# A change to a kernel

A Trainium2 kernel in raw Bass. Each change is traced through the code before it is run; then its result is given, and at the end why.

## The inputs

From the reference program:

~~~python
D_MODEL = 1024
BATCH = 1
SEQ = 512
DEPTH = 2
CTX_LEN = 256
GRID_W = 64
D_MIX = D_MODEL
W_ATTN = D_MIX // 4
W_FOURIER = D_MIX // 4
W_CONV = D_MIX // 4
W_POOL = D_MIX // 4
HEAD_DIM = 64
N_Q_HEADS = W_ATTN // HEAD_DIM
N_KV_HEADS = 2
Q_PER_KV = N_Q_HEADS // N_KV_HEADS
N_FOURIER_HEADS = 4
FOURIER_HEAD_DIM = W_FOURIER // N_FOURIER_HEADS
CONV_WIDTH = 31
POOL_WINDOWS = (2, 4, 8, 16)
POOL_GROUP = W_POOL // len(POOL_WINDOWS)
D_FF = -(-(8 * D_MODEL) // (3 * 256)) * 256
ROPE_THETA = 10000.0
Q_BLOCK = 128
EPS = 1e-6
ATTN_SCALE = HEAD_DIM ** -0.5
OFF_Q = 0
OFF_K = OFF_Q + N_Q_HEADS * HEAD_DIM
OFF_V = OFF_K + N_KV_HEADS * HEAD_DIM
OFF_F = OFF_V + N_KV_HEADS * HEAD_DIM
OFF_C = OFF_F + W_FOURIER
OFF_P = OFF_C + 2 * W_CONV
D_IN = OFF_P + W_POOL
RET_HEADS = 8
RET_DK = 64
RET_DV = 128
RET_CHUNK = 128
CONV_W = 1024
CONV_K = 3
MLA_HEADS = 8
MLA_NOPE = 128
MLA_ROPE = 64
MLA_DV = 128
Q_LORA = 384
KV_LORA = 256
ATTN_BLOCK = 128
ROPE_BASE = 10000.0
def setup_inputs(seed=0):
    out = dict(first_inputs(seed))
    for name, value in second_inputs(seed + 1).items():
        if name != "x":
            out[name + "_2"] = value
    return out
def setup_inputs(seed=0):
    import zlib
    import numpy as np
    out = dict(_drawn_inputs(seed))
    spreads = {}
    factors = {'g_norm1': 3.294,
     'q_norm_g': 8.0,
     'k_norm_g': 8.0,
     'conv_dw_b': 4.54,
     'conv_ln_g': 6.771,
     'conv_ln_b': 6.039,
     'pool_scale': 5.072,
     'post_norm_2': 3.716,
     'even_conv_b_2': 30.727,
     'ret_gn_2': 6.412,
     'q_a_norm_2': 8.0,
     'kv_a_norm_2': 4.925}
    for name, (base, spread) in spreads.items():
        noise = np.random.default_rng([zlib.crc32(name.encode()), seed]).standard_normal(out[name].shape)
        drawn = base * np.exp(spread * noise) if base else spread * noise
        out[name] = __import__('jax').numpy.asarray(drawn.astype(out[name].dtype))
    for name, factor in factors.items():
        out[name] = (out[name] * factor).astype(out[name].dtype)
    return out
~~~

## The kernel

This version passes the check below. Parts that the changes do not touch are left out, as marked.

~~~python
from contextlib import ExitStack
import numpy as np
import concourse.bass as bass
from concourse import mybir
F32 = mybir.dt.float32
F32R = mybir.dt.float32r
I32 = mybir.dt.int32
ALU = mybir.AluOpType
ACT = mybir.ActivationFunctionType
AX = mybir.AxisListType
P = 128
NX, NC = 512, 256
NT = NX + NC
DC = 8
# ... lines 15 to 21 left out
SEGS = [(0, NX), (NX, NC)]
GLU_AT = [HALO, NX + 3 * HALO]
GLU_W = NT + 4 * HALO
PP_AT = [POOLPAD, NX + 3 * POOLPAD]
PP_W = NT + 4 * POOLPAD
# ... lines 27 to 29 left out
def plan():
    gemms, used = [], {}
    j = 0
    for name, kc, n in (
        [x for l in range(2) for x in (
            (f"win{l}", 8, 13), (f"wout{l}", 8, 8),
# ... lines 36 to 45 left out
GEMM = {g.name: g for g in GEMMS}
# ... lines 47 to 60 left out
def _par_layout():
    at = 0
    for l in range(2):
        PAR[f"mod{l}"] = (at, 96)
# ... lines 65 to 84 left out
def wait(eng, sem, value):
    if isinstance(value, int) and value <= 0:
        return
    eng.wait_ge(sem, value)
def build_program(nc, d):
    stack = ExitStack()
    with stack:
# ... lines 92 to 95 left out
        def sb(name, width, dt=F32):
# ... lines 97 to 99 left out
        Xf = sb("resid", DC * NT)
        X = Xf[:, :].rearrange("p (c t) -> p c t", c=DC)
        xhi_t, xlo_t = sb("operand_hi", DC * NT, F32R), sb("operand_lo", DC * NT, F32R)
        XH = xhi_t[:, :].rearrange("p (c t) -> p c t", c=DC)
        XL = xlo_t[:, :].rearrange("p (c t) -> p c t", c=DC)
# ... lines 105 to 116 left out
        silu_c = at("silu_c", 2 * DC * P, F32, SBUF_END - 8 * DC * P)
        mod_half = [cosT, sinT]
        def pa(name):
            a, w = PAR[name]
            return par[:, a:a + w]
# ... lines 122 to 128 left out
        projf = sb("proj", 6 * NT)
        PR = projf[:, :].rearrange("p (c t) -> p c t", c=6)
        vtok = sb("vtok", NT)
        gluf = sb("glu", 2 * GLU_W)
        glu = gluf[:, :].rearrange("p (c t) -> p c t", c=2)
        accf = sb("conv_acc", 2 * NT)
# ... lines 135 to 144 left out
        W = [sb(f"work{s}", NT) for s in range(8)]
# ... lines 146 to 150 left out
        hhi_t, hlo_t = sb("hidden_hi", FH * NT, F32R), sb("hidden_lo", FH * NT, F32R)
        HH = hhi_t[:, :].rearrange("p (c t) -> p c t", c=FH)
        HL = hlo_t[:, :].rearrange("p (c t) -> p c t", c=FH)
        fsilu, fh = sb("ffn_silu", NT), sb("ffn_h", NT)
# ... lines 155 to 165 left out
        ce_c, ce_u, ce_y, ce_s, ce_z = (at(n, NX + 2, F32, zone + i * 2112) for i, n in enumerate(("ce_c", "ce_u", "ce_y", "ce_s", "ce_z")))
# ... lines 167 to 172 left out
        QR = X[:, :, NX:NT]
# ... lines 174 to 179 left out
        LKH, LKL = (at(f"latent_kv_{x}", 2 * NX, F32R, SBUF_END - 8 * DC * P + x_at * 4)[:, :].rearrange("p (c t) -> p c t", c=2)
# ... lines 181 to 186 left out
        assert max(endA, endB, endD) <= SBUF_END - 8 * DC * P
        def ps(name, width):
            return stack.enter_context(nc.psum_tensor(name, [P, width], F32))
        G = [ps("prod0", 1024), ps("prod1", 1024)]
        M0, M1, MM = ps("misc0", 1024), ps("misc1", 512), ps("misc2", 512)
        def sem(name):
            return stack.enter_context(nc.semaphore(name))
        raw_landed = [sem(f"raw_landed{s}") for s in range(RAW)]
        hi_ready, lo_ready = sem("hi_ready"), sem("lo_ready")
        panel_done = sem("panel_done")
        bank_free = [sem("bank_free0"), sem("bank_free1")]
        mod_step, shift_used, c_ready, c_landed = sem("mod_step"), sem("shift_used"), sem("c_ready"), sem("c_landed")
        shift_read = sem("shift_read")
        half_landed = [sem("half_landed0"), sem("half_landed1")]
        par_landed, x_landed, small_landed = sem("par_landed"), sem("x_landed"), sem("small_landed")
        rope_landed, out_landed = sem("rope_landed"), sem("out_landed")
# ... lines 203 to 209 stand in the diff
            sem("ft_ready"), sem("ft_copied"), [sem("dft_landed0"), sem("dft_landed1"), sem("dft_landed2")], sem("dft_used"), sem("fy_copied"))
        mp_ready, rb_ready, turned, turn_copied = sem("mp_ready"), sem("rb_ready"), sem("turned"), sem("turn_copied")
        qk_normed, rot_ready, rope_done = sem("qk_normed"), sem("rot_ready"), sem("rope_done")
        scores_ready, negmax_ready, exp_done = sem("scores_ready"), sem("negmax_ready"), sem("exp_done")
        probs_ready, probsT_ready, probsT_copied, pv_done = (
            sem("probs_ready"), sem("probsT_ready"), sem("probsT_copied"), sem("pv_done"))
        gated = sem("gated")
        ln_sum, ln_centered, ln_spread, ln_scaled, ln_act, pool_ready = (
            sem("ln_sum"), sem("ln_centered"), sem("ln_spread"), sem("ln_scaled"), sem("ln_act"), sem("pool_ready"))
        h_hi, h_lo = sem("h_hi"), sem("h_lo")
        decay_landed, ret_scores, ret_masked, ret_pv, ret_copied, ret_normed = (
            [sem("decay_landed0"), sem("decay_landed1")], sem("ret_scores"), sem("ret_masked"), sem("ret_pv"), sem("ret_copied"), sem("ret_normed"))
        ce_tick, trig = sem("ce_tick"), sem("trig")
        def where(g, i, u):
            jj = g.j0 + u
            shift = ring_shift(jj + 4 * i if isinstance(i, int) else jj + 4)
# ... lines 226 to 240 left out
        def tok(l):
            return (NT, SEGS) if l == 0 else (NX, SEGS[:1])
        def small_out(l, m):
            return M0 if m else G[1 - GEMM[f"wout{l}"].j0 % 2]
        def win_width(l, p):
            return NT if l == 0 or p in (6, 7, 8) else NX
        def units1(l):
            out = [(h, 128 * b, 0, NT) for h in range(4) for b in range(4)]
            if l == 0:
                out += [(h, NX + 128 * b, NX, NC) for h in range(4) for b in range(2)]
            return out
        def head_ends(units):
            ends, start = {}, 0
            for n, u in enumerate(units):
# ... lines 255 to 257 left out
            return ends
        units2 = [(h, 128 * b, 0, 128 * (b + 1)) for h in range(8) for b in range(4)]
        def mixer_steps(l):
            segs = range(len(tok(l)[1]))
            steps = ([("mean", 0, s) for s in segs] + [("square", 0, 0), ("sum", 0, 0)] + [("spread", 0, s) for s in segs]
                     + [("silu", 0, 0)] + [(kind, m, s) for kind in ("pointwise", "pool") for m in range(2) for s in segs])
            return {4 + k: step for k, step in enumerate(steps)}
        def op_order(units, steps):
            ends, order = head_ends(units), []
            for i in range(len(units)):
                if i - 1 in ends:
                    order.append(("end", i - 1))
                if i in steps and steps[i][0] in ("pointwise", "pool"):
                    order.append(("step", i))
# ... lines 272 to 277 stand in the diff
            sp.dma_start(silu_c[:, :], d["c"]).then_inc(c_landed, 16)
            sp.dma_start(par[:, :], d["par"]).then_inc(par_landed, 16)
            sp.dma_start(con[:, :], d["con"]).then_inc(par_landed, 16)
            def slot_of_mod(k):
                if k < MOD_DVE:
                    sp.wait_ge(shift_used, k + 1)
                else:
                    sp.wait_ge(mod_step, mods_done(k))
            def first_mod(r):
                return r // 2 + MOD_DVE * (1 - r % 2)
            def mod_panel(k):
                r = mod_ring(k)
                if MOD_FIRST <= k < MOD_FIRST + RAW:
                    wait(sp, lo_ready, JMOD - RAW + (k - MOD_FIRST) + 1)
                elif k < MOD_FIRST and r >= RAW:
                    slot_of_mod(first_mod(r - RAW))
                elif k >= MOD_FIRST:
                    slot_of_mod(k - RAW)
                sp.dma_start(raw[r % RAW][:, 0:DC * P], d["wmod"][k]).then_inc(raw_landed[r % RAW], 16)
            def panels(name, first=0, stop=None):
                g = GEMM[name]
                def body(i, u):
                    j, _, _, slot, _ = where(g, i, u)
                    p = 4 * i + u
                    if isinstance(p, int) and not first <= p < (stop or g.n):
                        return
                    if isinstance(j, int) and j < RAW:
                        slot_of_mod(first_mod(MOD_FIRST - RAW + j))
                    elif isinstance(j, int) and JMOD <= j < JMOD + RAW:
# ... lines 307 to 316 left out
            panels("win0")
            panels("wout0", 0, 2)
            for k in range(MOD_FIRST, MOD_ALL):
                mod_panel(k)
            panels("wout0", 2)
            for g in GEMMS[2:12]:
                panels(g.name)
            for g in GEMMS[12:]:
                panels(g.name)
            for c in range(DC):
                sp.wait_ge(resid_ready, DC + c + 1)
                sp.dma_start(d["out"][:, c, :], X[:, c, 0:NX]).then_inc(out_landed, 16)
            sp.wait_ge(out_landed, 16 * DC)
        @block.gpsimd
        def _(pool):
            for c in range(1, DC):
# ... lines 333 to 342 stand in the diff
                each_panel(pool, g, body)
        @block.tensor
        def _(pe):
            n = dict(sq=0, inst=0, op=0, rope=0, unit=0, turn=0, added=0, direct=0, spread=0)
            xh, xl = (lambda k: XH[:, k, :]), (lambda k: XL[:, k, :])
            def big(name, xh, xl, width, ready=0, after=None, ready_sem=operand_lo):
                g = GEMM[name]
                def body(i, u):
                    j, b, used, _, _ = where(g, i, u)
                    p = 4 * i + u
                    pe.wait_ge(lo_ready, j + 1)
                    wait(pe, bank_free[b], used)
                    first = isinstance(p, int) and p == 0
# ... lines 356 to 362 stand in the diff
                                mm = pe.matmul(G[b][:, t0:t0 + tn], w[b][:, k * P:(k + 1) * P], a[:, t0:t0 + tn],
                                               start=(k == 0 and q == 0), stop=(k == g.kc - 1 and q == 2))
                    mm.then_inc(panel_done, 1)
                    if after is not None:
                        after(p)
                each_panel(pe, g, body)
            def sum_squares(nchunks, width, sq_tiles, by_head=False, total=None):
                h, nb = (2, width // P) if by_head else (1, width // P)
                sel = co("half") if by_head else ones[:, 0:1]
                wait(pe, sd_ready, n["inst"])
                if total is not None:
                    n["added"] += DC - 1
                    pe.wait_ge(square_added, n["added"])
                for c in range(nchunks):
                    if total is None:
                        n["direct"] += 1
                        pe.wait_ge(sq_ready, n["direct"])
                    square = sq_tiles[n["sq"] % 2] if total is None else total
# ... lines 381 to 387 left out
            def spread_roots(width, sq_tiles, free=None):
                pe.wait_ge(rs_ready, n["spread"] + 1)
                if free is not None:
# ... lines 391 to 406 left out
            def small_product(l, weights, source, segs, kc, m):
                wait(pe, operand_lo, n["op"] - (1 if m else 0))
                o = small_out(l, m)
                for k in range(kc):
                    for s, (t0, tn) in enumerate(segs):
# ... lines 412 to 419 left out
            def attention(units, score, value, out, keys_tiles, steps={}, step=None):
                ends = head_ends(units)
                order = op_order(units, steps)
# ... lines 423 to 434 left out
                def weigh(i):
                    h, q0, k0, nk = units[i]
                    pe.wait_ge(probsT_copied, base + i + 1)
                    first = i == 0 or units[i - 1][0] != h
                    if first:
                        done = [e for e in sorted(ends) if e < i]
                        wait(pe, operand_lo, n["op"] + (order["end", done[-2]] + 1 if len(done) > 1 else 0))
# ... lines 442 to 459 left out
            for k in range(MOD_DVE):
                r = mod_ring(k)
                pe.wait_ge(raw_landed[r % RAW], 16 * (r // RAW + 1))
                for c in range(DC):
                    mm = pe.matmul(M0[:, 2 * k:2 * k + 2], raw[r % RAW][:, c * P:(c + 1) * P], silu_cp[:, 2 * c:2 * c + 2],
                                   start=(c == 0), stop=(c == DC - 1))
                mm.then_inc(shift_used, 1)
            for l in range(2):
                width, segs = tok(l)
                if l == 0:
                    rms(1, NT, W, free=lambda: pe.wait_ge(shift_read, 1), total=W[1])
                else:
                    rms(1, NT, W, total=fh)
                n["op"] += DC
                def qk_norm(p, l=l):
# ... lines 475 to 481 left out
                    if p == 11:
                        freed(pe, GEMM[f"win{l}"].j0 + 8)
                        turn(W[5], NT // P, lambda: None)
                big(f"win{l}", xh, xl, lambda p, l=l: win_width(l, p), ready=n["op"], after=qk_norm)
# ... lines 486 to 500 left out
                for tb in range(nb):
                    pe.wait_ge(ft_copied, fb + tb + 1)
                    pe.wait_ge(dft_landed[tb % 3], 16 * (2 * l + tb // 3 + 1))
                    t0, tn = SEGS[tb // 4]
# ... lines 505 to 512 left out
                for m in range(2):
                    small_product(l, lambda k, m: wf[:, k, m * P:(m + 1) * P], lambda k, s: PR[:, k, segs[s][0]:segs[s][0] + segs[s][1]],
                                  segs, 2, m)
                wait(pe, operand_lo, n["op"])
# ... lines 517 to 524 left out
                steps = mixer_steps(l)
                products = [i for i in steps if steps[i][0] in ("pointwise", "pool")]
                def mixer_step(i, order, l=l, segs=segs, steps=steps, products=products, width=width):
                    kind, m, s = steps[i]
                    t0, tn = segs[s]
                    done = 2 * l + s
                    if kind == "mean":
                        pe.wait_ge(conv_tick, CONV * (2 * len(segs)) + (CONV * 4 if l else 0))
# ... lines 533 to 537 left out
                    elif kind == "sum":
                        sum_squares(2, width, W[4:8])
                    elif kind == "spread":
# ... lines 541 to 545 left out
                        mm.then_inc(rb_ready if s == len(segs) - 1 else ln_spread, 1)
                        n["spread"] += s == len(segs) - 1
                    elif kind in ("pointwise", "pool"):
                        k = products.index(i)
                        if k:
                            pe.wait_ge(operand_lo, n["op"] + order["step", products[k - 1]] + 1)
# ... lines 552 to 560 left out
                attention(units1(l), score1,
# ... lines 562 to 564 left out
                wait(pe, operand_lo, n["op"])
                big(f"wout{l}", xh, xl, width, ready=n["op"])
                rms(1, width, W, total=W[1])
                n["op"] += DC
# ... lines 569 to 573 left out
            n["op"] += DC
# ... lines 575 to 582 left out
            big("ev", xh, xl, NX, ready=n["op"], after=ev_after)
# ... lines 584 to 595 left out
            for h in range(8):
# ... lines 597 to 601 left out
                for q, (jb, c0, cn) in enumerate(RET_AT):
# ... lines 603 to 613 left out
            big("eg", xh, xl, NX, ready=n["op"], after=lambda p: head_norm(p + 1))
# ... lines 615 to 620 left out
            rms(DC, NX, W, free=lambda: pe.wait_ge(resid_ready, DC))
            n["op"] += DC
            big("oin", xh, xl, NX, ready=n["op"])
            def latent_norm(p):
                if p in (0, 2):
                    sum_squares(3 - p // 2, NX, WL)
                elif p == 1:
                    spread_roots(NX, WL)
                elif p == 3:
                    spread_roots(NX, WL, lambda: pe.wait_ge(t_ready, 8 * DC + 3))
                elif p == 4:
                    freed(pe, GEMM["oin"].j0 + 5)
                    rotate(kr[:, 0:NX], co("perm2"))
            big("ogate", xh, xl, NX, ready=n["op"], after=latent_norm)
# ... lines 635 to 641 left out
            big("ok", kvh, kvl, NX, ready=n["op"], after=rotate_query)
            big("ov", kvh, kvl, NX, ready=n["op"],
                after=lambda p: turn_value("ov", GEMM["ov"].j0 + p - 1) if p else None)
# ... lines 645 to 658 left out
        def _(act):
# ... lines 660 to 667 left out
            def stage(name, evac=None, after=None):
                g = GEMM[name]
                def body(i, u):
                    j, b, _, _, _ = where(g, i, u)
                    act.wait_ge(panel_done, j + 1)
                    if evac is not None:
                        evac(i, u, G[b], bank_free[b])
                    js = g.j0 + u + (4 * i if isinstance(i, int) else 4)
                    high(js + 2, (g.j0 + u + 2) // RAW + i + ring_shift(js + 2))
                    if after is not None:
                        after(i, u)
                each_panel(act, g, body)
            def rms(sources, width, Wt, ready):
                for c, src in enumerate(sources):
# ... lines 682 to 685 left out
            def square(c, src, width, tile, total, ready):
# ... lines 687 to 691 left out
                n["sq"] += c == DC - 1
            def root(width, dim, heads=1):
# ... lines 694 to 696 left out
                nc.scalar.activation(rootT[:, a:a + k], MM[:, 0:k], ACT.Sqrt, bias=eps,
                                     scale=1.0 / dim).then_inc(sd_ready, 1)
                n["inst"] += 1
            def high_operand(dst, src, scale=None):
                if scale is None:
                    nc.scalar.activation(dst, src, ACT.Copy).then_inc(operand_hi, 1)
                else:
                    nc.scalar.activation(dst, src, ACT.Copy, scale=scale).then_inc(operand_hi, 1)
                n["op"] += 1
            def norm_mod(l, which, width):
                root(width, 1024)
                if l == 0 and which == 0:
                    high(0, ring_shift(0))
                    high(1, ring_shift(0))
                for c in range(DC):
                    act.wait_ge(t_ready, n["t"] + 1)
                    n["t"] += 1
                    for s, (t0, tn) in enumerate([s for s in SEGS if s[0] < width]):
                        m = 2 * ((24 if which else 0) + c) + s
                        ins = nc.scalar.activation(XH[:, c, t0:t0 + tn], W[4 + c % 4][:, t0:t0 + tn], ACT.Identity,
                                                   bias=pa(f"mod{l}")[:, m:m + 1])
                    ins.then_inc(operand_hi, 1)
                    n["op"] += 1
            def normed_high(dst, Wt):
                for c in range(len(dst)):
                    act.wait_ge(t_ready, n["t"] + 1)
                    n["t"] += 1
                    high_operand(dst[c], Wt[6 + c % 2][:, 0:NX])
            def mix_out(src, dst, scale=None):
                act.wait_ge(mp_ready, n["mp"] + 1)
                n["mp"] += 1
                high_operand(dst, src, scale)
            def attention(units, scale, tiles, finish, steps={}, step=None):
                ends = head_ends(units)
                base = n["unit"]
                def exps(i):
                    nk = units[i][3]
# ... lines 734 to 736 left out
                    nc.scalar.activation(tiles[0][i % 2][:, 0:nk], G[i % 2][:, 0:nk], ACT.Exp, bias=stat[:, 4 + s:5 + s],
# ... lines 738 to 759 left out
            nc.scalar.activation(silu_cp[:, :], pa("c"), ACT.Silu)
# ... lines 761 to 763 left out
            for l in range(2):
                width, segs = tok(l)
                nseg = len(segs)
                if l == 0:
                    for c in range(DC):
                        square(c, X[:, c, 0:NT], NT, W[0], W[1], lambda c: None)
                norm_mod(l, 0, NT)
# ... lines 771 to 773 left out
                def win_out(i, u, src, free, l=l, segs=segs):
                    p = 4 * i + u
                    tw = win_width(l, p)
                    if p in (0, 2):
                        if p == 2:
                            freed(act, GEMM[f"win{l}"].j0 + 1)
                        ins = nc.scalar.activation(pA[:, 0:tw], src[:, 0:tw], ACT.Sigmoid)
                    elif p in (1, 3):
                        return
                    elif p > 10:
                        for s, (t0, tn) in enumerate(segs):
                            ins = nc.scalar.activation(pp[:, p - 11, PP_AT[s]:PP_AT[s] + tn], src[:, t0:t0 + tn], ACT.Copy)
                    elif p != 8:
                        ins = nc.scalar.activation(PR[:, (p - 2) if p < 8 else (p - 9), 0:tw], src[:, 0:tw], ACT.Copy)
                    else:
                        ins = nc.scalar.activation(W[5][:, 0:tw], src[:, 0:tw], ACT.Copy)
                    ins.then_inc(free, 1)
                def qk_norm(i, u, l=l):
# ... lines 792 to 797 left out
                    if p == 11:
                        n["turn"] += 1
                        act.wait_ge(turned, n["turn"])
                        nc.scalar.activation(vtok[:, 0:NT], M0[:, 0:NT], ACT.Copy).then_inc(turn_copied, 1)
# ... lines 802 to 821 left out
                for m in range(2):
                    mix_out(small_out(l, m)[:, 0:width], XH[:, 2 + m, 0:width])
                def finish1(h, q0, qn):
                    part = slice(64 * (h % 2), 64 * (h % 2) + 64)
                    high_operand(XH[part, h // 2, q0:q0 + qn], M1[part, 0:qn])
                def mixer_step(kind, m, s, l=l, segs=segs, width=width):
                    t0, tn = segs[s]
# ... lines 829 to 831 left out
                    elif kind == "sum":
                        root(width, 256)
                    elif kind == "silu":
                        act.wait_ge(ln_scaled, 2 + l)
                        for c in range(2):
                            nc.scalar.activation(acc[:, c, 0:width], acc[:, c, 0:width], ACT.Silu,
                                                 scale=pa(f"lng{l}")[:, c:c + 1], bias=pa(f"lnb{l}")[:, c:c + 1]).then_inc(ln_act, 1)
                    elif kind == "pointwise":
                        mix_out(MM[:, 0:tn], XH[:, 4 + m, t0:t0 + tn])
                    elif kind == "pool":
                        mix_out(MM[:, 0:tn], XH[:, 6 + m, t0:t0 + tn], pa(f"psc{l}")[:, m:m + 1])
                attention(units1(l), 0.125, (W[0:2], W[2:4]), finish1, mixer_steps(l), mixer_step)
                def mod_load(i, u, base, count):
                    if isinstance(i, int) and 4 * i + u >= count:
                        return
                    wait(act, mod_step, 16 * i + mods_done(MOD_ALL + base + u - 1))
                    for q in range(2):
                        act.dma_start(mod_half[q][:, :], d["wmod"][MOD_ALL + base + 4 * i + u, :, q * NX:(q + 1) * NX]
# ... lines 850 to 858 stand in the diff
                for half in range(2):
                    g = GEMM[f"fin{l}{half}"]
                    def silu(i, u, src, free, g=g):
                        if u % 2 == 0:
                            wait(act, bank_free[(g.j0 + u - 1) % 2], (g.j0 + u - 1) // 2 + 2 * i + 1)
                            nc.scalar.activation(fsilu[:, 0:width], src[:, 0:width], ACT.Silu).then_inc(free, 1)
                    def hidden(i, u, g=g):
                        if u % 2:
                            _, b, used, _, _ = where(g, i, u)
                            act.wait_ge(bank_free[b], used + 1)
                            nc.scalar.activation(HH[:, 2 * i + u // 2, 0:width], fh[:, 0:width], ACT.Copy).then_inc(h_hi, 1)
                    def hidden_and_mod(i, u, hidden=hidden, half=half):
                        if l == 0:
                            mod_load(i, u, 8 + 30 * half, 22)
                        hidden(i, u)
                    stage(g.name, silu, hidden_and_mod)
                    def mod_and_square(i, u, half=half):
                        if l == 0:
                            mod_load(i, u, 30 + 30 * half, 4 if half else 8)
# ... lines 878 to 883 left out
            normed_high([XH[:, c, 0:NX] for c in range(DC)], W)
# ... lines 885 to 894 left out
            def value_stage(name, tiles, dst):
                def out(i, u, src, free):
                    nc.scalar.activation(tiles[(GEMM[name].j0 + u) % 2][:, 0:NX], src[:, 0:NX], ACT.Copy).then_inc(free, 1)
                def by_token(p):
                    act.wait_ge(turned, n["turn"] + 1)
                    nc.scalar.activation(dst[:, :, p * P:(p + 1) * P],
# ... lines 901 to 937 left out
            def ce_high(i, u):
                if u == 3:
                    act.wait_ge(t_ready, t0 + i + 1)
                    nc.scalar.activation(MH[:, i, :], ce_z[:, 0:NX], ACT.Copy).then_inc(operand_hi, 1)
# ... lines 942 to 947 left out
            rms([X[:, c, 0:NX] for c in range(DC)], NX, W, lambda c: act.wait_ge(resid_ready, c + 1))
            root(NX, 1024)
            normed_high([XH[:, c, 0:NX] for c in range(DC)], W)
# ... lines 951 to 955 left out
            def latent_norm(i, u):
# ... lines 957 to 960 left out
                elif p == 2:
                    root(NX, 256)
                    normed_high([LQH[:, c, :] for c in range(3)], WL)
                elif p == 4:
# ... lines 965 to 974 left out
            act.wait_ge(operand_lo, n["op"])
# ... lines 976 to 979 left out
            def finish2(h, q0, qn):
                gates[0] += 1
                act.wait_ge(gated, gates[0])
                high_operand(XH[:, h, 0:NX], SG[:, h, :])
# ... lines 984 to 988 left out
        def _(dve):
            n = dict(inst=0, op=0, t=0, step=0, rope=0, unit=0, squared=0, added=0, spread=0)
            def link(ins):
                n["step"] += 1
                ins.then_inc(dve_step, 1)
# ... lines 994 to 1011 left out
                n["spread"] += 1
                dve.wait_ge(rb_ready, n["spread"])
                return M0[:, 0:width]
            def invert(width, Wt):
                invert_roots(width, Wt)
                return inverted(width)
            def low_operand(dst, src, hi, scale=None):
                dve.wait_ge(operand_hi, n["op"] + 1)
                if scale is None:
                    ins = nc.vector.tensor_tensor(dst, src, hi.bitcast(F32), ALU.subtract)
                else:
                    ins = nc.vector.scalar_tensor_tensor(dst, src, scale, hi.bitcast(F32), ALU.mult, ALU.subtract)
                ins.then_inc(operand_lo, 1)
                n["op"] += 1
# ... lines 1026 to 1052 stand in the diff
                for c in range(k + 1):
                    if c < k:
                        wait(dve, operand_lo, n["op"] - (1 if c < 2 else 0))
                        nc.vector.scalar_tensor_tensor(Wt[6 + c % 2][:, 0:NX], sources[c], gain[:, c:c + 1], r,
                                                       ALU.mult, ALU.mult).then_inc(t_ready, 1)
                        n["t"] += 1
                    if c:
                        low_operand(low[:, c - 1, 0:NX], Wt[6 + (c - 1) % 2][:, 0:NX], high[:, c - 1, 0:NX])
            def norm_post(Yt, gain, Wt):
                r = invert(NX, Wt)
                for c in range(DC):
                    t = Wt[4 + c % 2][:, 0:NX]
                    link(nc.vector.scalar_tensor_tensor(t, Yt[:, c, :], gain[:, c:c + 1], r, ALU.mult, ALU.mult))
                    nc.vector.tensor_tensor(X[:, c, 0:NX], X[:, c, 0:NX], t, ALU.add).then_inc(resid_ready, 1)
# ... lines 1067 to 1073 left out
            def mod_product(k, u, halves, landed):
                junk = PR[:, 0, :] if isinstance(k, int) and MOD_FIRST <= k < MOD_ALL else M1
                for q in range(2):
                    dve.wait_ge(*landed(q))
                    wait(dve, mod_step, 4 * (k - MOD_DVE) + 2 * q)
                    if not (isinstance(k, int) and k in MOD_STARTS):
# ... lines 1080 to 1094 left out
                src = raw[r % RAW]
                mod_product(k, k, (src[:, 0:NX], src[:, NX:2 * NX]), lambda q: (raw_landed[r % RAW], 16 * (r // RAW + 1)))
            def half_mod(i, u, base, count):
                if isinstance(i, int) and 4 * i + u >= count:
                    return
                mod_product(4 * i + (MOD_ALL + base + u), u, [m[:, :] for m in mod_half],
                            lambda q: (half_landed[q], 64 * i + 16 * (base + u + 1)))
                if isinstance(i, int) and 4 * i + u == count - 1:
                    last_sums(MOD_ALL + base + count - 1)
            def modulation(l, which):
                m3 = pa(f"mod{l}").rearrange("p (m s) -> p m s", s=2)
                for s in range(2):
                    ins = nc.vector.scalar_tensor_tensor(afac[:, 16 * which + 8 * s:16 * which + 8 * s + 8],
# ... lines 1108 to 1119 stand in the diff
                        ins = nc.vector.scalar_tensor_tensor(X[:, p, t0:t0 + tn], G[b][:, t0:t0 + tn],
                                                             pa(f"mod{l}")[:, col:col + 1],
                                                             X[:, p, t0:t0 + tn], ALU.mult, ALU.add)
                    ins.then_inc(bank_free[b], 1)
                    if after is not None:
                        after(p)
                if squares is not None:
                    add_square(7, *squares)
            def attention(units, scale, tiles, finish, masked, beside=None, steps={}, step=None):
                ends = head_ends(units)
                base = n["unit"]
                def tops(i):
                    nk = units[i][3]
# ... lines 1133 to 1147 left out
                for i in range(len(units)):
# ... lines 1149 to 1151 left out
                    if beside is not None:
# ... lines 1153 to 1165 left out
            shift = pa("mod0")[:, 0:2 * MOD_DVE]
            nc.vector.tensor_tensor(shift, shift, M0[:, 0:2 * MOD_DVE], ALU.add).then_inc(shift_read, 1)
            dve.wait_ge(shift_read, 1)
            n["squared"] += DC
            n["added"] += DC - 1
            modulation(0, 0)
            dve.wait_ge(x_landed, 16)
            for l in range(2):
                width, segs = tok(l)
                norm_mod(l, 0, NT)
                g = GEMM[f"win{l}"]
                for c in range(2):
                    for a, b_ in ((0, HALO), (GLU_AT[0] + NX, GLU_AT[1]), (GLU_AT[1] + NC, GLU_W)):
                        nc.vector.memset(glu[:, c, a:b_], 0.0)
                    for a, b_ in ((0, POOLPAD), (PP_AT[0] + NX, PP_AT[1]), (PP_AT[1] + NC, PP_W)):
                        ins = nc.vector.memset(pp[:, c, a:b_], 0.0)
                    if l == 1:
                        nc.vector.memset(glu[:, c, GLU_AT[1]:GLU_AT[1] + NC], 0.0)
                        ins = nc.vector.memset(pp[:, c, PP_AT[1]:PP_AT[1] + NC], 0.0)
                link(ins)
                for c in range(2):
# ... lines 1187 to 1189 left out
                    for s, (t0, tn) in enumerate(segs):
                        ins = nc.vector.tensor_tensor(glu[:, c, GLU_AT[s]:GLU_AT[s] + tn], G[b][:, t0:t0 + tn],
                                                      pA[:, t0:t0 + tn], ALU.mult)
                    ins.then_inc(bank_free[b], 1)
                freed(dve, g.j0 + 1)
                freed(dve, g.j0 + 3)
                runs = [(c, s, t0, tn) for c in range(2) for s, (t0, tn) in enumerate(segs)]
# ... lines 1197 to 1202 left out
                def conv_taps(first, stop):
                    with dve.Fori(first, stop) as tap:
                        for k, (c, s, t0, tn) in enumerate(runs):
# ... lines 1206 to 1212 left out
                for p in range(5, 11):
                    if 2 <= p - 3 <= 5:
                        invert_roots(win_width(l, p - 1), W, 2)
                    if 2 <= p - 4 <= 5:
                        c, tw = p - 4, win_width(l, p - 2)
                        r = inverted(tw)
                        nc.vector.scalar_tensor_tensor(PR[:, c, 0:tw], PR[:, c, 0:tw], pa(f"qg{l}" if c < 4 else f"kg{l}"), r,
# ... lines 1220 to 1224 left out
                def pooling(c, g=g, segs=segs):
# ... lines 1226 to 1237 left out
                    for s, (t0, tn) in enumerate(segs):
                        a = PP_AT[s]
                        for side, q in enumerate((a, a + tn - 8)):
                            tab = co("edge")[:, 16 * c + 8 * side:16 * c + 8 * side + 8]
                            ins = nc.vector.tensor_tensor(pB[:, q:q + 8], pB[:, q:q + 8], tab, ALU.mult)
                    link(ins)
                    for s, (t0, tn) in enumerate(segs):
                        a = PP_AT[s]
                        ins = nc.vector.scalar_tensor_tensor(pp[:, c, a:a + tn], pB[:, a:a + tn], co("invw")[:, c:c + 1],
                                                             pp[:, c, a:a + tn], ALU.mult, ALU.subtract)
                    ins.then_inc(pool_ready, 1)
                for m in range(2):
                    low_operand(XL[:, 2 + m, 0:width], small_out(l, m)[:, 0:width], XH[:, 2 + m, 0:width])
                def finish1(_, h, q0, qn):
                    part = slice(64 * (h % 2), 64 * (h % 2) + 64)
                    low_operand(XL[part, h // 2, q0:q0 + qn], M1[part, 0:qn], XH[part, h // 2, q0:q0 + qn])
# ... lines 1254 to 1258 left out
                def mixer_step(kind, m, s, l=l, segs=segs, width=width):
                    t0, tn = segs[s]
                    done = 2 * l + s
                    if kind == "mean":
                        dve.wait_ge(ln_sum, done + 1)
                        for c in range(2):
                            ins = nc.vector.scalar_tensor_tensor(acc[:, c, t0:t0 + tn], MM[:, 0:tn], -1.0 / 256,
                                                                 acc[:, c, t0:t0 + tn], ALU.mult, ALU.add)
                        ins.then_inc(ln_centered, 1)
                    elif kind == "sum":
                        invert_roots(width, W[4:8])
                    elif kind == "spread":
                        if s == len(segs) - 1:
                            inverted(tn)
                        else:
                            dve.wait_ge(ln_spread, 1)
                        for c in range(2):
                            ins = nc.vector.tensor_tensor(acc[:, c, t0:t0 + tn], acc[:, c, t0:t0 + tn], MM[:, 0:tn], ALU.mult)
                        ins.then_inc(ln_scaled, 1)
                    elif kind == "pointwise":
                        low_operand(XL[:, 4 + m, t0:t0 + tn], MM[:, 0:tn], XH[:, 4 + m, t0:t0 + tn])
                    elif kind == "pool":
                        low_operand(XL[:, 6 + m, t0:t0 + tn], MM[:, 0:tn], XH[:, 6 + m, t0:t0 + tn], pa(f"psc{l}")[:, m:m + 1])
# ... lines 1282 to 1288 stand in the diff
                freed(dve, last(f"wout{l}") - 1)
                norm_mod(l, 1, width)
                for half in range(2):
                    g = GEMM[f"fin{l}{half}"]
                    def hidden(i, u, g=g, l=l, half=half):
                        if l == 0 and u % 2 == 0:
                            half_mod(i, u, 8 + 30 * half, 22)
                        if u % 2 == 0:
                            return
                        j, b, used, _, _ = where(g, i, u)
                        e = FH * (2 * l + half) + 2 * i + u // 2
                        dve.wait_ge(panel_done, j + 1)
                        dve.wait_ge(bank_free[1 - b], (g.j0 + u - 1) // 2 + 2 * i + 1)
                        wait(dve, h_lo, e)
# ... lines 1303 to 1305 left out
                        nc.vector.tensor_tensor(HL[:, c, 0:width], fh[:, 0:width], HH[:, c, 0:width].bitcast(F32),
                                                ALU.subtract).then_inc(h_lo, 1)
                        if l == 0:
                            half_mod(i, u, 8 + 30 * half, 22)
                    each_panel(dve, g, hidden)
                    gated_add(f"fout{l}{half}", l, segs, 40,
                              (lambda p, half=half: half_mod(0, p, 30 + 30 * half, 4 if half else 8)) if l == 0 else None,
# ... lines 1313 to 1318 left out
            norm_plain([X[:, c, 0:NX] for c in range(DC)], pa("pre")[:, 0:8], W, XH, XL)
# ... lines 1320 to 1340 left out
            for h in range(8):
# ... lines 1342 to 1344 left out
                for jb, c0, cn in RET_AT:
                    src = G[h % 2][:, c0:c0 + cn] if c0 < 1024 else M0[:, 512 * (h % 2):512 * (h % 2) + cn]
                    ins = nc.vector.tensor_tensor(scT[h % 2][:, c0:c0 + cn], src, decay[h % 2][:, 0:cn], ALU.mult)
                ins.then_inc(ret_masked, 1)
            def head_normed(h):
                r = inverted(NX)
                nc.vector.scalar_tensor_tensor(RT[:, h, :], RT[:, h, :], pa("gn")[:, h:h + 1], r, ALU.mult,
# ... lines 1352 to 1354 left out
            for p in range(8):
# ... lines 1356 to 1360 left out
                wait(dve, operand_lo, n["op"])
# ... lines 1362 to 1372 left out
            def short_conv(i, u):
# ... lines 1374 to 1379 left out
                elif u == 1:
# ... lines 1381 to 1390 left out
                elif u == 2:
                    dve.wait_ge(ce_tick, 3 * i + 3)
                    nc.vector.tensor_tensor(ce_c[:, 0:NX], G[b][:, 0:NX], ce_y[:, 0:NX], ALU.mult).then_inc(bank_free[b], 1)
                else:
                    dve.wait_ge(bank_free[1 - b], (g.j0 + u - 1) // 2 + 2 * i + 1)
                    dve.wait_ge(bank_free[b], used + 1)
                    dve.wait_ge(operand_lo, op0 + i)
                    nc.vector.tensor_tensor(ce_z[:, 0:NX], ce_c[:, 0:NX], ce_s[:, 0:NX], ALU.mult).then_inc(t_ready, 1)
                    dve.wait_ge(operand_hi, op0 + i + 1)
                    nc.vector.tensor_tensor(ML[:, i, :], ce_z[:, 0:NX], MH[:, i, :].bitcast(F32), ALU.subtract).then_inc(operand_lo, 1)
# ... lines 1401 to 1413 left out
            norm_post(Y, pa("post")[:, 0:8], W)
            dve.wait_ge(resid_ready, 8)
            norm_plain([X[:, c, 0:NX] for c in range(DC)], pa("pre")[:, 8:16], W, XH, XL)
            norm_plain([LAT[:, c, :] for c in range(3)], pa("qa"), WL, LQH, LQL)
            norm_plain([LAT[:, c, :] for c in range(3, 5)], pa("kva"), WL, LKH, LKL)
# ... lines 1419 to 1422 left out
            def finish2(unit, h, q0, qn):
# ... lines 1424 to 1426 left out
                low_operand(XL[:, h, 0:NX], SG[:, h, :], XH[:, h, 0:NX])
# ... lines 1428 to 1436 left out
            norm_post(Y2, pa("post")[:, 8:16], WY)
# ... lines 1438 to 1442 left out
def panels(inp):
# ... lines 1444 to 1449 left out
    for l in range(2):
# ... lines 1451 to 1455 left out
        add(f"wout{l}", [panel(inp["w_out"][l], run(P * m)) for m in range(8)])
# ... lines 1457 to 1480 left out
def parameters(inp):
# ... lines 1482 to 1485 left out
    for l in range(2):
        b = chunked(inp["b_mod"][l])
        put(f"mod{l}", np.repeat(b, 2, axis=1))
# ... lines 1489 to 1555 left out
def kernel(**inputs):
# ... lines 1557 to 1570 left out
    arrays = {
        "par": parameters(inp), "con": constants(),
        "xt": np.concatenate([inp["x"][0], inp["ctx"][0]]).T.reshape(DC, P, NT).transpose(1, 0, 2),
        "wmod": np.concatenate([np.stack([panel(inp["w_mod"][0], np.arange(P * m, P * m + P)) for m in range(MOD_DVE)]),
                                np.asarray(inp["w_mod"]).transpose(0, 2, 1).reshape(96, P, DC * P)[MOD_DVE:]]),
# ... lines 1576 to 1583 left out
    d["out"] = nc.dram_tensor("out_x", (P, DC, NX), F32, kind="ExternalOutput").ap()
# ... lines 1585 to 1587 left out
    return np.ascontiguousarray(out.transpose(1, 0, 2).reshape(DC * P, NX).T)[None]
~~~

## The check

Each version is built for the chip and then run in the instruction-level simulator with its race detector on. The run must end, and the outputs must be finite and agree with the reference within bounds. A version can fail by a data race, a semaphore race, a deadlock, NaN or inf, wrong values, a read of memory that it has not written, or a refusal by the build. The simulator fills memory that was never written with NaN and refuses most reads of bytes that still belong to an earlier tile.

## Change 1, to the kernel above

~~~diff
--- before.py
+++ after.py
@@ -203,7 +203,7 @@
         sq_ready, sq_used, sd_ready, rs_ready = sem("sq_ready"), sem("sq_used"), sem("sd_ready"), sem("rs_ready")
         square_ready, square_added = sem("square_ready"), sem("square_added")
         t_ready = sem("t_ready")
-        operand_hi, operand_lo = sem("operand_hi"), sem("operand_lo")
+        operand_hi, operand_lo, odd_lo = sem("operand_hi"), sem("operand_lo"), sem("odd_lo")
         resid_ready = sem("resid_ready")
         conv_tick, dve_step, act_step = sem("conv_tick"), sem("dve_step"), sem("act_step")
         ft_ready, ft_copied, dft_landed, dft_used, fy_copied = (
@@ -272,6 +272,9 @@
             order.append(("end", len(units) - 1))
             return {what: k for k, what in enumerate(order)}
         RET_AT = [(0, 0, 512), (1, 512, 384), (3, 896, 128), (2, 1024, 256)]
+        def mix_ops(l):
+            return 2 + len(op_order(units1(l), mixer_steps(l)))
+        MODULATED = {"win0": 0, "fin00": DC + mix_ops(0), "win1": 2 * DC + mix_ops(0), "fin10": 3 * DC + mix_ops(0) + mix_ops(1)}
         block = stack.enter_context(nc.Block())
         @block.sync
         def _(sp):
@@ -333,10 +336,22 @@
                 pool.wait_ge(square_ready, c + 1)
                 wait(pool, square_added, c - 1)
                 nc.gpsimd.tensor_tensor(W[1][:, :], W[1][:, :], W[0][:, :], ALU.add).then_inc(square_added, 1)
+            def odd_lows(name):
+                l, which = int(name[3]), int(name[0] == "f")
+                for c in range(1, DC, 2):
+                    pool.wait_ge(operand_hi, MODULATED[name] + c + 1)
+                    for s, (t0, tn) in enumerate(SEGS if name != "fin10" else SEGS[:1]):
+                        m = 2 * (24 * which + c) + s
+                        ins = nc.gpsimd.scalar_tensor_tensor(XL[:, c, t0:t0 + tn], W[4 + c % 4][:, t0:t0 + tn],
+                                                             pa(f"mod{l}")[:, m:m + 1], XH[:, c, t0:t0 + tn].bitcast(F32),
+                                                             ALU.add, ALU.subtract)
+                    ins.then_inc(odd_lo, 1)
             for g in GEMMS:
                 def body(i, u, g=g):
                     j, b, _, slot, _ = where(g, i, u)
                     w = g.kc * P
+                    if g.name in MODULATED and isinstance(i, int) and 4 * i + u == 2:
+                        odd_lows(g.name)
                     pool.wait_ge(hi_ready, j + 1)
                     nc.gpsimd.tensor_tensor(wlo[b][:, 0:w], raw[slot][:, 0:w], whi[b][:, 0:w].bitcast(F32),
                                             ALU.subtract).then_inc(lo_ready, 1)
@@ -356,7 +371,9 @@
                     tw = width(p) if callable(width) else width
                     segs = [s for s in SEGS if s[0] < tw]
                     for k in range(g.kc):
-                        if first:
+                        if first and name in MODULATED and k % 2:
+                            pe.wait_ge(odd_lo, DC // 2 * list(MODULATED).index(name) + k // 2 + 1)
+                        elif first:
                             wait(pe, ready_sem, ready - g.kc + k + 1)
                         for q, (w, a) in enumerate(((whi, xh(k)), (whi, xl(k)), (wlo, xh(k)))):
                             for t0, tn in segs:
@@ -850,9 +867,11 @@
                                       ).then_inc(half_landed[q], 16)
                 def chunk_square(c, g, width, tile, total):
                     square(c, X[:, c, 0:width], width, tile, total, lambda c: freed(act, g.j0 + c))
+                if l == 0:
+                    mod_load(0, 0, 0, 8)
                 def mod_and_square(i, u, l=l):
                     if l == 0:
-                        mod_load(i, u, 0, 8)
+                        mod_load(0, 4 * i + u + 1, 0, 8)
                     chunk_square(4 * i + u, GEMM[f"wout{l}"], width, W[0], W[1])
                 stage(f"wout{l}", None, mod_and_square)
                 norm_mod(l, 1, width)
@@ -1026,27 +1045,30 @@
             def norm_mod(l, which, width):
                 r = invert(width, W)
                 ws = [s for s in SEGS if s[0] < width]
+                op0, odd0 = n["op"], DC // 2 * (2 * l + which)
                 def low(c):
-                    dve.wait_ge(operand_hi, n["op"] + 1)
+                    dve.wait_ge(operand_hi, op0 + c + 1)
                     for s, (t0, tn) in enumerate(ws):
                         m = 2 * ((24 if which else 0) + c) + s
                         ins = nc.vector.scalar_tensor_tensor(XL[:, c, t0:t0 + tn], W[4 + c % 4][:, t0:t0 + tn],
                                                              pa(f"mod{l}")[:, m:m + 1],
                                                              XH[:, c, t0:t0 + tn].bitcast(F32), ALU.add, ALU.subtract)
-                    ins.then_inc(operand_lo, 1)
-                    n["op"] += 1
+                    ins.then_inc(operand_lo, 2)
                 for c in range(DC):
                     if c >= 4:
-                        dve.wait_ge(operand_lo, n["op"] - 1)
+                        if c % 2:
+                            dve.wait_ge(odd_lo, odd0 + (c - 4) // 2 + 1)
+                        else:
+                            dve.wait_ge(operand_lo, op0 + c - 2)
                     for s, (t0, tn) in enumerate(ws):
                         a = 16 * which + 8 * s + c
                         ins = nc.vector.scalar_tensor_tensor(W[4 + c % 4][:, t0:t0 + tn], X[:, c, t0:t0 + tn], afac[:, a:a + 1],
                                                              r[:, t0:t0 + tn], ALU.mult, ALU.mult)
                     ins.then_inc(t_ready, 1)
                     n["t"] += 1
-                    if c:
+                    if c % 2:
                         low(c - 1)
-                low(DC - 1)
+                n["op"] += DC
             def norm_plain(sources, gain, Wt, high, low):
                 r = invert(NX, Wt)
                 k = len(sources)
@@ -1108,12 +1130,14 @@
                                                          m3[:, 8 + 24 * which:16 + 24 * which, s], 1.0,
                                                          pa(("g1", "g2")[which] + str(l)), ALU.add, ALU.mult)
                 link(ins)
-            def gated_add(name, l, segs, m0, after=None, squares=None):
+            def gated_add(name, l, segs, m0, after=None, squares=None, before=None):
                 g = GEMM[name]
                 for p in range(g.n):
                     j, b, _, _, _ = where(g, 0, p)
                     if p and squares is not None:
                         add_square(p - 1, *squares)
+                    if before is not None:
+                        before(p)
                     dve.wait_ge(panel_done, j + 1)
                     for s, (t0, tn) in enumerate(segs):
                         col = 2 * (m0 + p) + s
@@ -1282,7 +1306,8 @@
                 attention(units1(l), 0.125, (W[0:2], W[2:4]), finish1, False, beside, mixer_steps(l), mixer_step)
                 if l == 0:
                     last_sums(MOD_ALL - 1)
-                gated_add(f"wout{l}", l, segs, 16, (lambda p: half_mod(0, p, 0, 8)) if l == 0 else None, (width, W[0], W[1]))
+                gated_add(f"wout{l}", l, segs, 16, None, (width, W[0], W[1]),
+                          (lambda p: half_mod(0, p, 0, 8)) if l == 0 else None)
                 if l == 0:
                     modulation(0, 1)
                 freed(dve, last(f"wout{l}"))
~~~

### Trace

1. The hunks, in order.
- Semaphore `odd_lo` is added.
- `mix_ops` and `MODULATED` give `operand_hi` bases for win0, fin00, win1 and fin10.
- GpSimd gains `odd_lows`: it writes XL[:, 1/3/5/7], reads W[5], W[7], XH and the mod columns, and runs before panel 2 of those four products.
- PE's first panel waits on `odd_lo` for odd k.
- ACT loads both halves of mod 0 before `stage("wout0")`, and mod p+1 after panel p.
- DVE `norm_mod` keeps only the even lows, each raising `operand_lo` by 2, with new slot waits.
- `gated_add` gains `before`, and `half_mod(0, p, 0, 8)` moves there for wout0.

2. Are the `operand_hi` bases right? `norm_mod` on ACT adds 8. Between win and fin there are two `mix_out(small_out(...))` calls, then one high per "end" and one per pointwise or pool step, which are exactly the entries of `op_order`. So win0 starts at 0, fin00 at 8+mix(0), win1 at 16+mix(0), and fin10 at 24+mix(0)+mix(1). The hidden part counts under `h_hi`. For l=0 there are 15 steps at units 4..18 of 24; for l=1 there are 9 at 4..12 of 16, so none falls outside. The bases agree.

3. Are the `odd_lo` counts right? GpSimd raises it 4 times per product. PE waits 4·index + k//2 + 1: for win0, k=1 gives 1 and k=7 gives 4; for fin10, k=7 gives 16. DVE uses `odd0 = 4·(2l+which)`, so 0, 4, 8, 12, in the same order as the dictionary and GEMMS. `int(name[3])` yields the layer for both name forms. Segments: both for all but fin10, which matches widths NT, NT, NT, NX. These close.

4. Is a W slot overwritten while still being read? The DVE order is write 0, write 1, low 0, write 2, write 3, low 2. At c=4 it waits `operand_lo` ≥ op0+2, which is low 0, the reader of W[4]. At c=5 it waits `odd_lo` ≥ odd0+1, which is GpSimd's low 1 on W[5]. At c=6 it waits op0+4, low 2. At c=7 it waits odd0+2, low 3. ACT's read of the same slot precedes each low through `operand_hi`. Every slot is closed.

5. Do the steps of 2 upset PE? For even k it waits op0+k+1: k=0 needs 1 and meets 2; k=2 needs 3 and meets 4; k=6 needs 7 and meets 8. The value 8 comes from low 6, issued after write 7, so DVE's last read of r in M0 is behind it as well. The total after `norm_mod` is still 8, so later `n["op"]` counts hold. Each semaphore has one incrementing engine: `operand_lo` DVE, `odd_lo` GpSimd.

6. Which later users relied on `operand_lo` covering the odd lows? Candidates include ACT's W[5] copy at win panel 8, `mix_out` into XH[:, 3], and DVE writes to XL[:, 3]. All follow `panel_done` of the first panel, and PE waited for all four odd lows before finishing that panel. The next `norm_mod` also comes after such panels. In the other direction, GpSimd writes XL[:, 1] only after `operand_hi`, which ACT raises after its stage waited for every panel of the preceding product. Closed.

7. Who wrote the bytes that GpSimd reads? W comes from DVE, ordered by `t_ready`, then ACT, then `operand_hi`; XH comes from ACT directly. The mod columns were already read by ACT as bias for the same chunk, so their writers precede `operand_hi`. All operands are SBUF, all 128 partitions, none in PSUM, which the Trainium skill (GPSIMD reference) requires. F32R output from GpSimd is also what `wlo` is. For the opcode on this engine, the Trainium skill does not say anything against it. GpSimd reads no bytes that another Q7 core wrote.

8. Can GpSimd's place in the queue deadlock? It must finish lows of panels j0 and j0+1 first. For win0 ACT issues `high(0)` and `high(1)` before any XH chunk; for the others they are issued in the previous stage by `high(js + 2)`. Neither needs this product's operands. Then GpSimd waits for chunk 1, ACT waits for DVE's write 1, and DVE stops at c=5 for low 1 only. Panel 2's low is needed only after PE's panel 0. Is the `== 2` trip always static? PE's own `first` needs i=0 static for its operand wait, and u=2 lies in that group. No cycle.

9. First mod load before wout0: the destination is cosT/sinT. It waits `mods_done(MOD_ALL - 1)`. The last of those steps are raised by DVE during attention, later than its rope reads of this layer, so the earlier readers are done. Could that wait hang? Mod panels MOD_FIRST to MOD_FIRST + RAW - 1 wait on `lo_ready` up to JMOD, the first two wout0 panels, whose highs ACT issued in stage win0. DVE's remaining attention work needs nothing further from ACT. It advances.

10. Middle and last trips: after panel p ACT waits `mods_done(MOD_ALL + p)`; DVE's `half_mod(p)` precedes `gated_add` p. `half_mod(p)` needs 16·(p+1), loaded after panel p-1. `add_square(p-1)` needs square p-1, which needs `gated_add` p-1 already issued. PE needs banks from p-2. After p=7 the argument 8 ≥ 8 returns. No cycle at p=0, 3 or 7, and there are 8 loads for 8 uses.

11. Junk in M1: `half_mod(0, 0)` now writes M1 without first waiting for wout0's panel 0. Could attention still use it? The last `finish1` low waits `operand_hi`, so PE's write and ACT's read are finished. DVE's own last read precedes `last_sums(MOD_ALL - 1)`, whose sums likely go through `link` and its wait on `dve_step`; VectorE is a strict FIFO in the Trainium skill (TensorE page). The wout0 product itself writes G. The body of `last_sums` is left out.

12. `modulation(0, 1)` reads sums from the last `half_mod(7)`. These are now older than `gated_add` 7, whose bank_free leads through ACT's square to `add_square(7)`, so the ordering is no weaker.

13. The riskiest new access is the M1 junk write at p=0, likely closed by `link`'s `dve_step` wait in `last_sums(MOD_ALL - 1)` together with the last low's `operand_hi` wait; next comes DVE's rewrite of W[5], closed by `odd_lo`. No fault was found, so the forecast is a pass, with remaining doubt in omitted lines.

Verdict before the run: it passes the check (chance of passing: 84 in 100).

### Result

The version was refused by the build.

~~~text
ValueError: I-886: Engine Pool is invalid for TensorScalarPtr instruction. Must be DVE. A scalar_tensor_tensor runs only on the Vector engine (DVE), and the compiler refuses the program. Use nc.vector.scalar_tensor_tensor
  line 358, in _: each_panel(pool, g, body)
  line 230, in each_panel: body(0, u)
  line 354, in body: odd_lows(g.name)
  line 345, in odd_lows: ins = nc.gpsimd.scalar_tensor_tensor(XL[:, c, t0:t0 + tn], W[4 + c % 4][:, t0:t0 + tn],
~~~

## Trying a fix

The message refuses the instruction, not its order: `nc.gpsimd.scalar_tensor_tensor` in `odd_lows` becomes a TensorScalarPtr instruction, which must run on DVE, and Pool is invalid for it. Change 1 introduced that call; step 7 wrongly let the opcode pass. The call forms W + mod - XH for the odd chunks of all four MODULATED products, so its one printed place is reached four times. GpSimd's accepted form is `tensor_tensor`, as used for `wlo` and `W[1]`, but it needs the biased full-precision value as a tensor. Returning the lows to DVE would undo the change. ACT already adds this bias, so for odd c it can store the fp32 sum in the same W slot, wait for that write, copy it to XH and then raise `operand_hi`. GpSimd then only subtracts XH from W.

~~~diff
--- before.py
+++ after.py
@@ -205,4 +205,5 @@
         t_ready = sem("t_ready")
         operand_hi, operand_lo, odd_lo = sem("operand_hi"), sem("operand_lo"), sem("odd_lo")
+        odd_sum = sem("odd_sum")
         resid_ready = sem("resid_ready")
         conv_tick, dve_step, act_step = sem("conv_tick"), sem("dve_step"), sem("act_step")
@@ -338,12 +339,9 @@
                 nc.gpsimd.tensor_tensor(W[1][:, :], W[1][:, :], W[0][:, :], ALU.add).then_inc(square_added, 1)
             def odd_lows(name):
-                l, which = int(name[3]), int(name[0] == "f")
                 for c in range(1, DC, 2):
                     pool.wait_ge(operand_hi, MODULATED[name] + c + 1)
                     for s, (t0, tn) in enumerate(SEGS if name != "fin10" else SEGS[:1]):
-                        m = 2 * (24 * which + c) + s
-                        ins = nc.gpsimd.scalar_tensor_tensor(XL[:, c, t0:t0 + tn], W[4 + c % 4][:, t0:t0 + tn],
-                                                             pa(f"mod{l}")[:, m:m + 1], XH[:, c, t0:t0 + tn].bitcast(F32),
-                                                             ALU.add, ALU.subtract)
+                        ins = nc.gpsimd.tensor_tensor(XL[:, c, t0:t0 + tn], W[4 + c % 4][:, t0:t0 + tn],
+                                                      XH[:, c, t0:t0 + tn].bitcast(F32), ALU.subtract)
                     ins.then_inc(odd_lo, 1)
             for g in GEMMS:
@@ -731,6 +729,11 @@
                     for s, (t0, tn) in enumerate([s for s in SEGS if s[0] < width]):
                         m = 2 * ((24 if which else 0) + c) + s
-                        ins = nc.scalar.activation(XH[:, c, t0:t0 + tn], W[4 + c % 4][:, t0:t0 + tn], ACT.Identity,
+                        dst = W[4 + c % 4][:, t0:t0 + tn] if c % 2 else XH[:, c, t0:t0 + tn]
+                        ins = nc.scalar.activation(dst, W[4 + c % 4][:, t0:t0 + tn], ACT.Identity,
                                                    bias=pa(f"mod{l}")[:, m:m + 1])
+                    if c % 2:
+                        ins.then_inc(odd_sum, 1)
+                        act.wait_ge(odd_sum, DC // 2 * (2 * l + which) + c // 2 + 1)
+                        ins = nc.scalar.activation(XH[:, c, 0:width], W[4 + c % 4][:, 0:width], ACT.Copy)
                     ins.then_inc(operand_hi, 1)
                     n["op"] += 1
~~~

GpSimd now issues only tensor_tensor, a form it already builds. `odd_sum` rises 4 times per `norm_mod`, reaching 16, and orders ACT's in-place sum before its copy; `operand_hi` orders both before GpSimd, and `odd_lo` still guards DVE's rewrite of W[5] and W[7]. `operand_hi` counts stay equal. The new risks are one more semaphore and a fault in the moved mod loads that the refusal hid; both look small. Chance of passing: 82 in 100.

The patched version passed the check.

The run confirms that the build accepts GpSimd's `tensor_tensor` and that the whole check passes; the patched version was not run on a chip. The patch cures the fault for the check. It gives up ACT's direct write of odd XH chunks: a sum and a wait now precede the copy. "Reached four times" is false of the call: `odd_lows` would be entered four times and issue 28 such instructions.

## Why change 1 failed

The rule that decides the case comes from the message: this opcode belongs to the Vector engine alone. The refusal goes by opcode and engine, so buffers, counts and order play no part, and SBUF operands do not help. Before the change these lines were safe because `low(c)` ran every chunk's fused add and subtract on `nc.vector`, and GpSimd's compute was `tensor_tensor` only.

On a chip. The build refuses this version, so no program exists and nothing reaches a chip.

The trace in hindsight. Step 7 went wrong: it took the new instruction as legal because it had found nothing against it, after checking memory, partitions and dtype only. F32R output was carried over from `wlo`, but `wlo` is written by `nc.gpsimd.tensor_tensor`, a different opcode.

The printed code gave the warning. Every visible `scalar_tensor_tensor` of the kernel before the change is on `nc.vector`. The change moved the form of `low(c)` to another engine with its `pa(f"mod{l}")[:, m:m + 1]` pointer scalar. That pattern raises the question; the refusal itself is stated by the message.

Step 8 says DVE stops at c=5 "for low 1 only", which is true of c=5 but leaves out the c=4 and c=6 waits for lows 0 and 2, which DVE issues itself, and the c=7 wait for GpSimd's low 3, which needs chunk 3 from ACT; the conclusion holds. The recounted `odd_lo` values and the mixer steps, 15 and 9, stand. The trace named no second fault, and the patched version showed none in the check.

To carry over. When a change moves an instruction to another engine, check that this exact opcode, pointer scalar included, is allowed there, separately from its memory and dtype. Here `scalar_tensor_tensor` is Vector only, while a plain `tensor_tensor` builds on GpSimd.
